# A change to a kernel

A Trainium2 kernel in Tile for eight cores. Each change is traced through the code before it is run; then its result is given, and at the end why.

## The inputs

From the reference program:

~~~python
D_MODEL = 1024
BATCH = 1
SEQ = 1024
DEPTH = 1
CHUNK = 64
D_MIX = D_MODEL
A_HEADS = 8
A_HEAD_DIM = 64
A_WIDTH = A_HEADS * A_HEAD_DIM
IDX_HEADS = 8
IDX_DIM = 32
TOPK_MAX = 256
B_HEADS = 4
B_KEY_DIM = 64
B_VAL_DIM = 128
B_WIDTH = B_HEADS * B_VAL_DIM
B_KEY_WIDTH = B_HEADS * B_KEY_DIM
GATE_RANK = 16
GATE_NORMALIZER = 16.0
N_BUCKETS = 32
MAX_DISTANCE = 128
D_FF = ((8 * D_MODEL + 3 * 256 - 1) // (3 * 256)) * 256
EPS = 1e-6
NEG = -1e30
SPLIT_SIZES = (
    A_WIDTH, A_WIDTH, A_WIDTH,
    IDX_HEADS * IDX_DIM, IDX_DIM, IDX_HEADS,
    B_KEY_WIDTH, B_KEY_WIDTH, B_WIDTH,
    GATE_RANK, B_WIDTH,
)
D_IN = sum(SPLIT_SIZES)
kernel_name = "hymba_dsa_gla_streaming_block"
_drawn_inputs = setup_float32
def setup_float32(seed: int = 0) -> dict:
    key = jax.random.key(0)
    ks = jax.random.split(key, 16)
    f32 = jnp.float32
    nrm = lambda k, shape, s: jax.random.normal(k, shape, f32) * s
    return {
        "x": nrm(ks[0], (BATCH, SEQ, D_MODEL), 1.0),
        "norm_mix": 1.0 + nrm(ks[1], (DEPTH, D_MODEL), 0.02),
        "w_in": nrm(ks[2], (DEPTH, D_MODEL, D_IN), D_MODEL ** -0.5),
        "w_gate_up": nrm(ks[3], (DEPTH, GATE_RANK, B_KEY_WIDTH), GATE_RANK ** -0.5),
        "b_gate": nrm(ks[4], (DEPTH, B_KEY_WIDTH), 0.01),
        "gla_norm": 1.0 + nrm(ks[5], (DEPTH, B_WIDTH), 0.02),
        "w_out": nrm(ks[6], (DEPTH, D_MIX, D_MODEL), D_MIX ** -0.5),
        "rel_bias": nrm(ks[7], (N_BUCKETS, A_HEADS), 0.2),
        "norm_ffn": 1.0 + nrm(ks[8], (DEPTH, D_MODEL), 0.02),
        "w_ffn_gate": nrm(ks[9], (DEPTH, D_MODEL, D_FF), D_MODEL ** -0.5),
        "w_ffn_up": nrm(ks[10], (DEPTH, D_MODEL, D_FF), D_MODEL ** -0.5),
        "w_ffn_down": nrm(ks[11], (DEPTH, D_FF, D_MODEL), D_FF ** -0.5),
        "norm_final": 1.0 + nrm(ks[12], (D_MODEL,), 0.02),
    }
def setup_float32(seed=0):
    import zlib
    import numpy as np
    out = dict(_drawn_inputs(seed))
    spreads = {}
    factors = {'b_gate': 8.0, 'gla_norm': 6.463, 'rel_bias': 4.689, 'norm_ffn': 4.352, 'norm_final': 2.89}
    for name, (base, spread) in spreads.items():
        noise = np.random.default_rng([zlib.crc32(name.encode()), seed]).standard_normal(out[name].shape)
        drawn = base * np.exp(spread * noise) if base else spread * noise
        out[name] = __import__('jax').numpy.asarray(drawn.astype(out[name].dtype))
    for name, factor in factors.items():
        out[name] = (out[name] * factor).astype(out[name].dtype)
    return out
def setup_inputs():
    return {k: jnp.asarray(v).astype(jnp.bfloat16) for k, v in setup_float32(0).items()}
~~~

## The kernel

This version passes the check below. Parts that the changes do not touch are left out, as marked.

~~~python
import math
from contextlib import ExitStack
import ml_dtypes
import numpy as np
import concourse.bass as bass
import concourse.tile as tile
from concourse import mybir
from concourse.libnrt import PhysicalAddress, get_dma_mask_from_physical, logical_to_physical_core_id
F32 = mybir.dt.float32
BF = mybir.dt.bfloat16
AF = mybir.ActivationFunctionType
ALU = mybir.AluOpType
AX = mybir.AxisListType
PSUM = bass.MemoryType.PSUM
NEG = -1e30
GROUP = [list(range(8))]
EPS = 1e-6
C_QA, C_KA, C_VA, C_QI, C_KI, C_WI, C_QB, C_KB, C_VB, C_GD, C_OG, C_END = (
    0, 512, 1024, 1536, 1792, 1824, 1832, 2088, 2344, 2856, 2872, 3384)
def input_shard_spec():
    return {"x": (None, ("core_a", "core_b", "hbm"), None)}
def _bucket(rel):
    n = np.abs(rel)
    nf = np.maximum(n, 1).astype(np.float32)
    large = 8 + (np.log(nf / np.float32(8)) / np.float32(math.log(16)) * np.float32(8)).astype(np.int32)
    return np.where(rel > 0, 16, 0) + np.where(n < 8, n, np.minimum(large, 15))
NR = 7
# ... lines 28 to 56 left out
def kernel(tc, ins, outs):
# ... lines 58 to 61 left out
    fl_d = nc.inline_tensor(fl_np, name="fl_const")
    w_in = ins["w_in"]
    V, S, G, T, SP = nc.vector, nc.scalar, nc.gpsimd, nc.tensor, nc.sync
    with ExitStack() as es:
        pool = es.enter_context(tc.tile_pool(name="p", bufs=1))
        wk2 = es.enter_context(tc.tile_pool(name="wk2", bufs=2))
        big = es.enter_context(tc.tile_pool(name="big", bufs=1))
        psa = es.enter_context(tc.tile_pool(name="psa", bufs=2, space=PSUM))
        psb = es.enter_context(tc.tile_pool(name="psb", bufs=4, space=PSUM))
        dram = es.enter_context(tc.tile_pool(name="dr", bufs=1, space=bass.MemoryType.DRAM))
        E_ = mybir.EngineType
        es.enter_context(tc.manual_schedule(engines={E_.PE, E_.Activation, E_.DVE, E_.Pool, E_.SP}))
        def sb(shape, dt, name):
            return pool.tile(shape, dt, name=name)
        def pa(name="pa"):
            return psa.tile([128, 1024], F32, name=name, tag="pa")
        def pb(name="pb"):
            return psb.tile([128, 512], F32, name=name, tag="pb")
        def pt(name="pt"):
            return psb.tile([128, 512], F32, name=name, tag="pb")[:].bitcast(BF).rearrange("p (k r) -> p k r", k=8)
        done = []
        def after(later, earlier):
            tc.add_manual_dep(later.ins, earlier.ins.name, mybir.DependencyInfo(mybir.DependencyClass.Sync, mybir.DependencyReason.DATA), reason="load order")
# ... lines 85 to 90 left out
        def rt(reg, shape, dt, name, at=None):
            n = 1
            for d in shape[1:]:
                n *= d
            nbytes = (n * (4 if dt == F32 else 2) + 31) // 32 * 32
            if at is not None:
                return big.tile(shape, dt, name=name, offset=at)
            t_ = big.tile(shape, dt, name=name, offset=cur[reg])
            cur[reg] += nbytes
            assert cur[reg] <= lim[reg], (reg, name, cur[reg] - lim[reg])
            return t_
        def load(out, in_, lag=4):
            d_ = SP.dma_start(out=out, in_=in_)
            if len(done) >= lag:
                after(d_, done[-lag])
            done.append(d_)
            return d_
        def small(out, in_):
            return SP.dma_start(out=out, in_=in_)
        woff = [A0]
        def win(c0, c1, name):
            n = c1 - c0
            t_ = big.tile([128, 8, n], BF, name=name, offset=woff[0])
            woff[0] += (8 * n * 2 + 31) // 32 * 32
            return t_, w_in[0, :, c0:c1].rearrange("(k p) c -> p k c", p=128)
        wz = sb([128, 512], BF, "wz")
        V.memset(wz[:].bitcast(F32), 0.0)
        def keep_hot(n, dst, dep=None):
            for i in range(n):
                m_ = T.matmul(dst, lhsT=wz[:, 0:128], rhs=wz[:], start=True, stop=True)
                if dep is not None and i == 0:
                    after(m_, dep)
        hot0 = pb("hot0")
        pid_t = T.partition_id()
        keep_hot(3, hot0[:])
        warm = sb([1, 2], F32, "warm")
        V.memset(warm[:, 0:1], 1.0)
        S.activation(out=warm[:, 1:2], in_=warm[:, 0:1], func=AF.Softplus)
        ident = sb([128, 128], BF, "ident")
        small(ident[:], id_d[:, 0:128])
        xt = sb([128, 1024], BF, "xt")
        small(xt[:], ins["x"][0, :, :])
        g8 = sb([8, 128], BF, "g8")
        small(g8[:], ins["norm_mix"][0, :].rearrange("(k p) -> k p", k=8))
        w_idx, src = win(C_QI, C_QB, "w_idx")
        small(w_idx[:], src)
        gx = sb([8, 128], BF, "gx")
        small(gx[0:8, :], ins["norm_ffn"][0, :].rearrange("(k p) -> k p", k=8))
        w_gd, src = win(C_GD, C_OG, "w_gd")
        small(w_gd[:], src)
        w_b, src_b = win(C_QB, C_VB, "w_b")
        load(w_b[:, 0:4, :], src_b[:, 0:4, :])
        nrow = sb([1, 1024], BF, "nrow")
        small(nrow[:], ins["norm_final"][:].unsqueeze(0))
        nlb = sb([128, 1024], BF, "nlb")
        wgu = sb([16, 256], BF, "wgu")
        small(wgu[:], ins["w_gate_up"][0, :, :])
        bgt = sb([1, 256], BF, "bgt")
        small(bgt[:], ins["b_gate"][0:1, :])
        oht = rt("B", [32, 384], BF, "oht")
        small(oht[:], oh_d[:, :])
        rbt = sb([32, 8], BF, "rbt")
        small(rbt[:], ins["rel_bias"][:, :])
        flip_ = sb([128, 128], BF, "flip_")
        small(flip_[:], id_d[:, 128:256])
        vmt = rt("E", [128, 1024], F32, "vmt")
        cft = sb([128, 385], F32, "cft")
        flt = sb([128, 88], F32, "flt")
        SP.dma_start(out=flt[:], in_=fl_d[bass.ds(SP.partition_id(), 1), :, :].rearrange("o p c -> (o p) c"))
        c16 = sb([128, 128], F32, "c16")
        def tables():
            G.iota(vmt[:], pattern=[[1, 1024]], base=0, channel_multiplier=0, allow_small_or_imprecise_dtypes=True)
            G.tensor_scalar(out=vmt[:], in0=vmt[:], scalar1=-2.0 ** -60, scalar2=None, op0=ALU.mult)
            G.tensor_tensor(out=vmt[:].rearrange("p (j c) -> p j c", j=8), in0=vmt[:].rearrange("p (j c) -> p j c", j=8), in1=flt[:, 68:76].unsqueeze(2).to_broadcast([128, 8, 128]), op=ALU.add)
            G.memset(vmt[0:64, 960:1024], NEG)
            G.memset(c16[:], -1.0 / 16)
            G.memset(cft[:, 384:385], -1.0 / 16)
            G.affine_select(out=cft[:, 0:128], in_=c16[:], pattern=[[1, 128]], base=0, channel_multiplier=-1, compare_op=ALU.is_ge, fill=0.0)
            G.affine_select(out=cft[:, 256:384], in_=c16[:], pattern=[[-1, 128]], base=-1, channel_multiplier=1, compare_op=ALU.is_ge, fill=0.0)
            G.tensor_copy(out=cft[:, 128:256], in_=cft[:, 0:128])
            G.tensor_scalar(out=cft[0:64, 128:256], in0=cft[0:64, 0:128], scalar1=1.0 / 16, scalar2=None, op0=ALU.add)
        kbuf = rt("C", [128, 15, 4, 128], BF, "kbuf")
        VB0 = cur["C"]
        vbuf = rt("C", [128, 15, 512], BF, "vbuf")
        kib = rt("C", [128, 15, 128], BF, "kib")
        nb = rt("D", [128, 8, 256], BF, "nb")
        D1 = cur["D"]
        qz = rt("E", [128, 8, 128], BF, "qz")
        gz = rt("C", [128, 3, 2, 128], BF, "gz")
        epsn = sb([128, 2], F32, "epsn")
        V.memset(epsn[:, 0:1], -0.5)
        V.memset(epsn[:, 1:2], 0.5)
        onesf = sb([128, 128], F32, "onesf")
        V.memset(onesf[:], 1.0)
# ... lines 185 to 190 left out
        G.memset(vbuf[:, 0:7, :].bitcast(F32), 0.0)
        def rstd_of(ss, n, name, eng=V, mul=1.0):
            r_ = sb(list(ss.shape), F32, name + "_r")
            eng.tensor_scalar(out=r_[:], in0=ss, scalar1=n * EPS, scalar2=mul, op0=ALU.add, op1=ALU.mult)
            G.tensor_tensor(out=r_[:], in0=r_[:], in1=epsn[:, 0:1].to_broadcast(list(ss.shape)), op=ALU.pow)
            return r_
# ... lines 197 to 199 left out
        for k in range(8):
            T.transpose(p1[k // 4][:, k % 4, :], xt[:, k * 128:(k + 1) * 128], ident[:])
        sq = rt("B", [128, 1024], BF, "sq")
        ss0 = sb([128, 1], F32, "ss0")
        scr = sb([128, 1024], BF, "scr")
        S.activation(out=sq[:], in_=xt[:], func=AF.Square, accum_out=ss0[:])
        gT = sb([128, 8], F32, "gT")
        V.tensor_copy(out=gT[:], in_=pgT[:, 0:8])
        xT = rt("B", [128, 8, 128], BF, "xT")
        def scale_g(q):
            V.tensor_tensor(out=xT[:, 4 * q:4 * q + 4, :], in0=p1[q][:, 0:4, :], in1=gT[:, 4 * q:4 * q + 4].unsqueeze(2).to_broadcast([128, 4, 128]), op=ALU.mult)
        scale_g(0)
        r0 = rstd_of(ss0[:], 1024, "r0")
        scale_g(1)
        dg = sb([128, 128], F32, "dg")
        V.tensor_scalar(out=dg[:], in0=ident[:], scalar1=r0[:, 0:1], scalar2=32.0, op0=ALU.mult, op1=ALU.mult)
        V.tensor_scalar(out=r0[:], in0=r0[:], scalar1=32.0, scalar2=None, op0=ALU.mult)
        hot0 = pb("hot0")
        keep_hot(2, hot0[:])
        pk = pb()
        for k in range(8):
            for c in range(4):
                T.matmul(pk[32 * c:32 * c + 32, 0:128], lhsT=w_idx[:, k, 256:288], rhs=xT[:, k, :], start=(k == 0), stop=(k == 7), tile_position=(0, 32 * c))
        prb = pb()
        T.matmul(prb[:, 0:128], lhsT=onesf[:], rhs=dg[:], start=True, stop=True)
        rb = sb([128, 128], F32, "rb")
        S.copy(out=rb[:], in_=prb[:, 0:128])
        kis = rt("B", [128, 128], BF, "kis")
        V.tensor_tensor(out=kis[:], in0=pk[:, 0:128], in1=rb[:], op=ALU.mult)
        dmy = sb([128, 4], F32, "dmy")
        S.copy(out=dmy[:, 0:1], in_=kis[:, 0:1])
        S.copy(out=dmy[:, 1:2], in_=dmy[:, 0:1])
        gate2 = S.copy(out=dmy[:, 2:3], in_=dmy[:, 1:2])
        after(load(w_b[:, 4:8, :], src_b[:, 4:8, :]), gate2)
        w_vb, src = win(C_VB, C_GD, "w_vb")
        for kk in (0, 4):
            load(w_vb[:, kk:kk + 4, :], src[:, kk:kk + 4, :])
        with tc.collective(replica_groups=GROUP, shared_outs=[kib[:, 7:15, :]], sems=1) as cc:
            (rs,) = cc.sems
            cc.remote_dma_broadcast_einops(kib[:, 7:15, :], kis[:], remote_sem=rs, repeat="R p f -> S p R f")
            hT = rt("B", [128, 8, 128], BF, "hT")
            G.tensor_tensor(out=hT[:], in0=xT[:], in1=rb[:].unsqueeze(1).to_broadcast([128, 8, 128]), op=ALU.mult)
            pq = pa()
            for t in range(2):
                for k in range(8):
                    T.matmul(pq[:, t * 128:(t + 1) * 128], lhsT=w_idx[:, k, t * 128:(t + 1) * 128], rhs=xT[:, k, :], start=(k == 0), stop=(k == 7))
            for k in range(8):
                T.matmul(pq[:, 256:264], lhsT=xT[:, k, :], rhs=w_idx[:, k, 288:296], start=(k == 0), stop=(k == 7))
            T.transpose(pgT[:, 8:16], gx[:], ident[0:8, 0:8])
            gxT = sb([128, 8], F32, "gxT")
            S.copy(out=gxT[:], in_=pgT[:, 8:16])
            tables()
            pgd = pb()
            for k in range(8):
                T.matmul(pgd[0:16, 0:128], lhsT=w_gd[:, k, :], rhs=xT[:, k, :], start=(k == 0), stop=(k == 7))
            pn = pb()
            T.matmul(pn[0:8, 0:384], lhsT=rbt[:], rhs=oht[:], start=True, stop=True)
            nbs = sb([8, 384], BF, "nbs")
            S.copy(out=nbs[:], in_=pn[0:8, 0:384])
            qT = rt("B", [128, 2, 128], BF, "qT")
            qT2 = rt("B", [128, 2, 128], BF, "qT2")
# ... lines 261 to 264 left out
            pz = pb()
            T.matmul(pz[:, 0:256], lhsT=gd[:], rhs=wgu[:], start=True, stop=False)
            T.matmul(pz[:, 0:256], lhsT=ones2[0:1, :], rhs=bgt[:], start=False, stop=True)
            sp = rt("B", [128, 256], F32, "sp")
            V.tensor_copy(out=qT2[:, :, 64:128], in_=qT[:, :, 64:128])
# ... lines 270 to 273 left out
            for h in range(4, 8):
                S.activation(out=dw[:, h, :], in_=ident[:], func=AF.Copy, scale=wi[:, 0, h // 4, h % 4:h % 4 + 1])
            S.activation(out=sp[:], in_=pz[:, 0:256], func=AF.Softplus, scale=-1.0)
            nbd = dram.tile([8, 384], BF, name="nbd")
            SP.dma_start(out=nbd[:], in_=nbs[:])
            w_k, src = win(C_KA, C_VA, "w_k")
            for kk in (0, 4):
                load(w_k[:, kk:kk + 4, :], src[:, kk:kk + 4, :])
            nbv = nbd[:]
            skew = bass.AP(nbv.tensor, nbv.offset, [[1, 128], [384, 8], [1, 256]])
            SP.dma_start(out=nb[:], in_=skew)
            w_v, src = win(C_VA, C_QI, "w_v")
            for kk in (0, 4):
                load(w_v[:, kk:kk + 4, :], src[:, kk:kk + 4, :])
            w_q, src = win(C_QA, C_KA, "w_q")
            for kk in (0, 4):
                load(w_q[:, kk:kk + 4, :], src[:, kk:kk + 4, :])
            w_og, src = win(C_OG, C_END, "w_og")
            for kk in (0, 4):
                load(w_og[:, kk:kk + 4, :], src[:, kk:kk + 4, :])
            glg = sb([128, 512], BF, "glg")
            load(glg[:], ins["gla_norm"][0, :].partition_broadcast(128))
            cc.wait_inc(rs, 16, acquire=[kib[:, 7:15, :]])
        kwin = rt("B", [128, 8, 128], BF, "kwin")
        V.tensor_copy(out=kwin[:], in_=kib[:, bass.ds(pid_v, 8), :])
        for h in range(4):
            V.tensor_scalar(out=dw[:, h, :], in0=ident[:], scalar1=wi[:, 0, h // 4, h % 4:h % 4 + 1], scalar2=None, op0=ALU.mult)
        hot0 = pb("hot0")
        keep_hot(2, hot0[:])
        x_ = [pb("x_"), pb("x_")]
        units = [(c, t, j) for c in range(2) for t in range(2) for j in range(4)]
        rls = [None] * 16
        rsum = sb([128, 16], F32, "rsum")
        rsw = sb([128, 16], F32, "rsw")
        def qk_pair(u):
            if u % 6 == 4:
                dst = [pb("pd")[:], pb("pd")[:]]
                if u == 4:
                    keep_hot(1, dst[0])
            else:
                d2 = pa("pd")
                dst = [d2[:, 0:512], d2[:, 512:1024]]
            for i in range(2):
                c, t, j = units[u + i]
                js = slice(32 * j, 32 * j + 32)
                kw = kwin[js, c * 4:c * 4 + 4, :].rearrange("p s k -> p (s k)")
                d_ = dst[i]
                if c == 0:
                    T.matmul(d_, lhsT=qT[js, t, :], rhs=kw, start=True, stop=True, tile_position=(32 * j, 0))
                else:
                    T.matmul(d_[:, 0:448], lhsT=qT[js, t, :], rhs=kw[:, 0:448], start=True, stop=True, tile_position=(32 * j, 0))
                    T.matmul(d_[:, 448:512], lhsT=qT2[js, t, :], rhs=kw[:, 448:512], start=True, stop=True, tile_position=(32 * j, 0))
            for i in range(2):
                rls[u + i] = rt("D", [128, 512], BF, f"rl{u + i}", at=D1 + ((u + i) % 8) * 1024)
                if (u % 6, i) in ((0, 0), (0, 1), (4, 0)):
                    S.activation(out=rls[u + i][:], in_=dst[i], func=AF.Relu, accum_out=rsum[:, u + i:u + i + 1])
                else:
                    V.tensor_scalar(out=rls[u + i][:], in0=dst[i], scalar1=0.0, scalar2=None, op0=ALU.max, op1=ALU.add, accum_out=rsum[:, u + i:u + i + 1])
        def add_unit(u):
            c, t, j = units[u]
            T.matmul(x_[c][:], lhsT=dw[:, 4 * t + j, :], rhs=rls[u][:], start=(t == 0 and j == 0), stop=(t == 1 and j == 3))
        ed = rt("B", [128, 256], F32, "ed")
        eb = rt("B", [128, 256], F32, "eb")
        ec = rt("B", [128, 256], F32, "ec")
        en = rt("B", [128, 256], F32, "en")
        dc = sb([128, 2], F32, "dc")
        qk_pair(0)
        qk_pair(2)
        qk_pair(4)
        for q, a_ in ([], [0, 2]), ([6], [1, 3]), ([8, 10], [4, 5, 6, 7]), ([12, 14], range(8, 16)):
            for u in q:
                qk_pair(u)
            for u in a_:
                add_unit(u)
        s12 = sb([128, 4], F32, "s12")
        jv = rt("D", [128, 1024], BF, "jv", at=D1 + 8320)
        ja = rt("D", [128, 1024], BF, "ja", at=D1 + 10368)
        xs = vmt
        me = sb([128, 2], F32, "me")
        mm = sb([128, 2], F32, "mm")
        def stats(c):
            S.activation(out=ja[:, c * 512:(c + 1) * 512], in_=x_[c][:], func=AF.Square, accum_out=s12[:, 2 + c:3 + c])
        def to_sbuf(c):
            cs = slice(c * 512, (c + 1) * 512)
            V.tensor_tensor(out=xs[:, cs], in0=x_[c][:], in1=vmt[:, cs], op=ALU.add)
        stats(0)
        to_sbuf(0)
        V.tensor_tensor_reduce(out=rsw[:], in0=rsum[:], in1=wi[:].rearrange("p c t j -> p (c t j)"), op0=ALU.mult, op1=ALU.add, scale=1.0, scalar=0.0, accum_out=s12[:, 0:1])
        stats(1)
        sg_ = sb([128, 1], F32, "sg_")
        wrr = sb([128, 3 * NR + 1, 2], F32, "wrr")
        wr = wrr[:, 0:NR + 1, :]
        ws = wrr[:, NR + 1:2 * NR + 1, :]
        wd = wrr[:, 2 * NR + 1:3 * NR + 1, :]
        tb = sb([128, 2], F32, "tb")
        pa_ = sb([128, 1], F32, "pa_")
        pb_ = sb([128, 1], F32, "pb_")
        cA = sb([128, 1], F32, "cA")
        cB = sb([128, 1], F32, "cB")
        S.activation(out=dmy[:, 3:4], in_=dmy[:, 2:3], func=AF.Exp, scale=0.0)
        V.tensor_tensor(out=me[:, 0:1], in0=s12[:, 0:1], in1=flt[:, 8:9], op=ALU.mult)
        V.tensor_tensor(out=sg_[:], in0=me[:, 0:1], in1=me[:, 0:1], op=ALU.mult)
        V.tensor_scalar(out=mm[:], in0=flt[:, 16:18], scalar1=me[:, 0:1], scalar2=None, op0=ALU.mult)
        V.scalar_tensor_tensor(out=me[:, 1:2], in0=s12[:, 2:3], scalar=s12[:, 3:4], in1=flt[:, 9:10], op0=ALU.add, op1=ALU.mult)
        V.tensor_scalar(out=sg_[:], in0=me[:, 1:2], scalar1=sg_[:, 0:1], scalar2=0.0, op0=ALU.subtract, op1=ALU.max)
        G.tensor_tensor(out=sg_[:], in0=sg_[:], in1=epsn[:, 1:2], op=ALU.pow)
        to_sbuf(1)
        V.scalar_tensor_tensor(out=tb[:], in0=flt[:, 13:15], scalar=sg_[:, 0:1], in1=mm[:], op0=ALU.mult, op1=ALU.add)
        V.tensor_scalar(out=wrr[:].rearrange("p n c -> p (n c)"), in0=flt[:, 24:24 + 2 * (3 * NR + 1)], scalar1=sg_[:, 0:1], scalar2=None, op0=ALU.mult)
        pc = pa("pc")
        T.matmul(pc[:, 0:256], lhsT=cft[:, 256:384], rhs=sp[:], start=True, stop=True)
        for t in range(2):
            T.matmul(pc[:, 768 + t:769 + t], lhsT=sp[:, t * 128:(t + 1) * 128], rhs=cft[:, 384:385], start=True, stop=True)
        T.matmul(pc[:, 256:512], lhsT=cft[:, 0:128], rhs=sp[:], start=True, stop=True)
        T.matmul(pc[:, 512:768], lhsT=cft[:, 128:256], rhs=sp[:], start=True, stop=True)
        def proj(w, n, out):
            for k in range(8):
                T.matmul(out, lhsT=hT[:, k, :], rhs=w[:, k, 0:n], start=(k == 0), stop=(k == 7))
        def projT(w, out):
            for t in range(4):
                for k in range(8):
                    T.matmul(out[:, t * 128:(t + 1) * 128], lhsT=w[:, k, t * 128:(t + 1) * 128], rhs=hT[:, k, :], start=(k == 0), stop=(k == 7))
        def h_pre():
            st_["qk"], st_["vb"] = pb(), pb()
            proj(w_b, 512, st_["qk"][:])
            proj(w_vb, 512, st_["vb"][:])
        def h0():
            S.activation(out=ed[:], in_=pc[:, 0:256], func=AF.Exp)
            S.activation(out=dc[:], in_=pc[:, 768:770], func=AF.Exp)
            S.activation(out=eb[:], in_=pc[:, 256:512], func=AF.Exp)
            G.tensor_copy(out=sts[:, 256:258], in_=dc[:])
            G.tensor_tensor(out=sts[:, 258:260], in0=dc[:], in1=sts[:, 256:258], op=ALU.subtract)
            st_["k"] = pb()
            projT(w_k, st_["k"])
        def h1():
            S.copy(out=kb[:], in_=st_["qk"][:, 256:512])
            S.mul(out=qb[:], in_=st_["qk"][:, 0:256], mul=0.125)
            S.activation(out=ec[:], in_=pc[:, 512:768], func=AF.Exp)
            G.tensor_tensor(out=kd[:], in0=kb[:], in1=ed[:], op=ALU.mult)
            G.tensor_tensor(out=g4[:, 0, :], in0=qb[:], in1=eb[:], op=ALU.mult)
        def h2():
            S.copy(out=vb[:], in_=st_["vb"][:])
            G.tensor_tensor(out=g4[:, 1, :], in0=qb[:], in1=ec[:], op=ALU.mult)
            pS = pb()
            st_["S"] = pS
            for h in range(4):
                T.matmul(pS[(h % 2) * 64:(h % 2) * 64 + 64, (h // 2) * 128:(h // 2) * 128 + 128], lhsT=kd[:, h * 64:(h + 1) * 64], rhs=vb[:, h * 128:(h + 1) * 128], start=True, stop=True)
            st_["v"] = pb()
            proj(w_v, 512, st_["v"][:])
        def h3():
            S.copy(out=sts[:, 0:256], in_=st_["S"][:, 0:256])
            S.copy(out=ks[:], in_=st_["k"][:].rearrange("p (t r) -> p t r", t=4))
            st_["q"] = pb()
            projT(w_q, st_["q"])
        def q_half(half):
            S.mul(out=qz[:].rearrange("p (t e) r -> p t e r", e=2)[half * 64:(half + 1) * 64, :, half, :],
                  in_=st_["q"][half * 64:(half + 1) * 64, :].rearrange("p (t r) -> p t r", t=4), mul=0.125)
        def h4():
            st_["vs"] = S.copy(out=vs[:], in_=st_["v"][:])
            S.activation(out=en[:], in_=pc[:, 512:768], func=AF.Exp, scale=-1.0)
            st_["og"] = pb()
            proj(w_og, 512, st_["og"][:])
        def h5():
            q_half(0)
            q_half(1)
            p5 = pt()
            st_["p5"] = p5
            for a in range(3):
                for t in range(2):
                    T.transpose(p5[:, a * 2 + t, :], g4[:, a, t * 128:(t + 1) * 128], ident[:])
        def h6():
            S.copy(out=gz[:], in_=st_["p5"][:, 0:6, :].rearrange("p (a t) r -> p a t r", a=3))
        def h_end():
            st_["att"] = pa()
            for h in range(4):
                o_ = (h % 2) * 512 + (h // 2) * 128
                e = slice((h % 2) * 64, (h % 2) * 64 + 64)
                T.matmul(st_["att"][:, o_:o_ + 128], lhsT=gz[e, 2, h // 2, :], rhs=gz[e, 1, h // 2, :], start=True, stop=True, tile_position=((h % 2) * 64, 0))
            S.copy(out=att0[:].rearrange("p (t e) r -> p t e r", e=2), in_=st_["att"][:].rearrange("p (e x) -> p e x", e=2)[:, :, 0:256].rearrange("p e (t r) -> p t e r", t=2))
        st_ = {}
        qb = rt("B", [128, 256], F32, "qb")
# ... lines 455 to 467 left out
        def probe(i):
            st_["probe"] = V.tensor_scalar(out=jv[:], in0=xs[:], scalar1=tb[:, 0:1], scalar2=None, op0=ALU.is_ge, op1=ALU.add, accum_out=cA[:])
            S.activation(out=ja[:], in_=xs[:], func=AF.Sign, bias=tb[:, 1:2], accum_out=cB[:])
        base = [sb([128, 2], F32, f"base{i}") for i in range(2)]
        def rounds(i, hook):
            probe(i)
            V.tensor_tensor(out=base[i % 2][:], in0=tb[:], in1=wd[:, i, :], op=ALU.add)
            if hook:
                hook()
            if i == 5:
                keep_hot(4, hot2[:, 0:512], st_["probe"])
            V.tensor_scalar(out=pa_[:], in0=cB[:], scalar1=-512.5, scalar2=None, op0=ALU.is_ge)
            V.scalar_tensor_tensor(out=pb_[:], in0=cA[:], scalar=255.5, in1=pa_[:], op0=ALU.is_ge, op1=ALU.add)
            V.scalar_tensor_tensor(out=tb[:], in0=ws[:, i, :], scalar=pb_[:, 0:1], in1=base[i % 2][:], op0=ALU.mult, op1=ALU.add)
        hot2 = pa("hot2")
        h_pre()
        KV = [kbuf[:, 7:15, :, :], vbuf[:, 7:15, :]]
# ... lines 485 to 492 left out
        with tc.collective(replica_groups=GROUP, shared_outs=KV + [str_[:]], sems=2) as cc:
# ... lines 494 to 502 left out
            d0 = dm[:, 0, 0:7, :]
            G.tensor_scalar(out=d0, in0=str_[:, 1:8, 256:258], scalar1=-1.0, scalar2=None, op0=ALU.add)
            G.tensor_tensor(out=d0, in0=d0, in1=str_[:, 1:8, 258:260], op=ALU.add)
            G.tensor_tensor(out=d0, in0=d0, in1=flt[:, 1:8].unsqueeze(2).to_broadcast([128, 7, 2]), op=ALU.mult)
            G.tensor_scalar(out=d0, in0=d0, scalar1=1.0, scalar2=None, op0=ALU.add)
            G.tensor_tensor(out=dm[:, 1, 0:7, :], in0=dm[:, 0, 0:7, :], in1=dm[:, 0, 1:8, :], op=ALU.mult)
            G.tensor_tensor(out=dm[:, 2, 0:7, :], in0=dm[:, 1, 0:7, :], in1=dm[:, 1, 2:9, :], op=ALU.mult)
            G.tensor_tensor(out=dm[:, 0, 0:7, :], in0=dm[:, 2, 0:7, :], in1=dm[:, 2, 4:11, :], op=ALU.mult)
            G.tensor_tensor(out=cj[:], in0=dm[:, 0, 0:7, :], in1=flt[:, 0:7].unsqueeze(2).to_broadcast([128, 7, 2]), op=ALU.mult)
            G.affine_select(out=dcj[:], in_=cj[:].rearrange("p j t -> p (j t)").unsqueeze(2).to_broadcast([128, 14, 128]), pattern=[[0, 14], [1, 128]], base=0, channel_multiplier=-1, compare_op=ALU.is_equal, fill=0.0)
            cc.wait_inc(rkv, inc, acquire=KV)
            rounds(5, h5)
            rounds(6, h6)
        cur["A"] = A0
        w_o = rt("A", [128, 8, 1024], BF, "w_o")
        src = ins["w_out"][0, :, :].rearrange("(k p) c -> p k c", p=128)
        for kk in range(0, 8, 2):
            d_ = load(w_o[:, kk:kk + 2, :], src[:, kk:kk + 2, :])
            if kk == 0:
                after(d_, st_["vs"])
        cnt = sb([128, 1], F32, "cnt")
        hi = sb([128, 2], F32, "hi")
        V.scalar_tensor_tensor(out=hi[:, 0:1], in0=wr[:, NR, 0:1], scalar=3.5, in1=tb[:, 0:1], op0=ALU.mult, op1=ALU.add)
        V.tensor_scalar(out=hi[:, 1:2], in0=hi[:, 0:1], scalar1=-1.0, scalar2=None, op0=ALU.mult)
        st_["cnt"] = V.tensor_scalar(out=jv[:], in0=xs[:], scalar1=hi[:, 0:1], scalar2=2.0 * NEG, op0=ALU.is_gt, op1=ALU.mult)
        S.activation(out=ja[:], in_=xs[:], func=AF.Sign, bias=hi[:, 1:2], accum_out=cnt[:])
        h_end()
        oab = sb([128, 1024], BF, "oab")
# ... lines 531 to 534 left out
        G.tensor_scalar(out=ix[:], in0=cnt[:], scalar1=-0.5, scalar2=-257.0, op0=ALU.mult, op1=ALU.add)
        G.tensor_scalar(out=ix[:], in0=ix[:], scalar1=0.0, scalar2=7.0, op0=ALU.max, op1=ALU.min)
        G.tensor_scalar(out=oh8[:], in0=flt[:, 80:88], scalar1=ix[:, 0:1], scalar2=4.0 * NEG, op0=ALU.is_lt, op1=ALU.mult)
        G.affine_select(out=att[:], in_=att0[:], pattern=[[0, 4], [1, 128]], base=0, channel_multiplier=-1, compare_op=ALU.is_ge, fill=0.0)
        def gla_state(pq_):
            for t in range(2):
                for j in range(7):
                    T.matmul(pq_[:, t * 128:(t + 1) * 128], lhsT=dcj[:, 2 * j + t, :], rhs=str_[:, j, t * 128:(t + 1) * 128], start=(j == 0), stop=(j == 6))
            for e in range(2):
                er = slice(e * 64, e * 64 + 64)
                S.copy(out=stb[:].rearrange("p (t e) v -> p t e v", e=2)[er, :, e, :], in_=pq_[er, 0:256].rearrange("p (t v) -> p t v", t=2))
            S.activation(out=oe[:], in_=st_["og"][:], func=AF.Tanh, scale=0.5)
            S.activation(out=oe[:], in_=oe[:], func=AF.Copy, bias=1.0)
            S.copy(out=og[:], in_=st_["og"][:])
            G.tensor_tensor(out=og[:], in0=oe[:], in1=og[:], op=ALU.mult)
        def gla_out(pob):
            for h in range(4):
                T.matmul(pob[:, h * 128:(h + 1) * 128], lhsT=att[:, h, :], rhs=vb[:, h * 128:(h + 1) * 128], start=True, stop=False)
                T.matmul(pob[:, h * 128:(h + 1) * 128], lhsT=gz[:, 0, h // 2, :], rhs=stb[:, h, :], start=False, stop=True)
            S.copy(out=obs[:], in_=pob[:])
            G.tensor_tensor(out=og[:], in0=obs[:], in1=og[:], op=ALU.mult)
            G.tensor_tensor(out=og[:], in0=og[:], in1=glg[:], op=ALU.mult)
        def gla_norm():
            for h in range(4):
                V.scalar_tensor_tensor(out=ja[:, h * 128:(h + 1) * 128], in0=obs[:, h * 128:(h + 1) * 128], scalar=1.0, in1=obs[:, h * 128:(h + 1) * 128], op0=ALU.mult, op1=ALU.mult, accum_out=oss[:, h:h + 1])
            orr = rstd_of(oss[:], 128, "orr", G, 1.0 / 32)
            G.tensor_tensor(out=oab[:, 512:1024].rearrange("p (h d) -> p h d", h=4), in0=og[:].rearrange("p (h d) -> p h d", h=4),
                            in1=orr[:].unsqueeze(2).to_broadcast([128, 4, 128]), op=ALU.mult)
        hot3 = pb("hot3")
        lgs, prs = [None] * 8, [None] * 8
        def logits(h):
            ps = pa()
            lgs[h] = ps
            for c in range(2):
                T.matmul(ps[:, c * 512:(c + 1) * 512], lhsT=qz[:, h, :], rhs=kbuf[:, bass.ds(pid_t + 4 * c, 4), h // 2, :], start=True, stop=(c == 0))
            T.matmul(ps[:, 768:1024], lhsT=flip_[:], rhs=nb[:, h, :], start=False, stop=True)
# ... lines 571 to 587 left out
        def masked_max(h):
            ps = lgs[h]
            V.tensor_tensor_reduce(out=ps[:], in0=ps[:], in1=madd[:], op0=ALU.add, op1=ALU.min, scale=-1.0, scalar=3e38, accum_out=mx[:, h:h + 1])
        def exps(h):
            prs[h] = rt("D", [128, 1024], BF, f"pr{h}", at=D1 + (h % 2) * 2048)
            S.activation(out=prs[h][:], in_=lgs[h][:], func=AF.Exp, bias=mx[:, h:h + 1], scale=-1.0, accum_out=den[:, h:h + 1])
        def flip_p(h, dst):
            for s in range(8):
                T.transpose(dst[:, s, :], prs[h][:, s * 128:(s + 1) * 128], ident[:])
        def evac_p(src, na):
            if na == 2:
                prT = [wk2.tile([128, 6, 128], BF, name="prT"), wk2.tile([128, 2, 128], BF, name="prU")]
            else:
                prT = [rt("D", [128, 8 - na, 128], BF, f"prT{na}", at=D1 + 4096 + na * 512), None]
            if na == 4:
                prT[1] = rt("D", [128, 4, 128], BF, "prU4", at=D1 + 7168)
            if na:
                S.copy(out=prT[1][:], in_=src[:, 8 - na:8, :])
            V.tensor_copy(out=prT[0][:], in_=src[:, 0:8 - na, :])
            return [prT[0][:, s, :] for s in range(8 - na)] + [prT[1][:, s, :] for s in range(na)]
        def weighted(h, prT):
            for s in range(8):
                T.matmul(po[:, h * 64:(h + 1) * 64], lhsT=prT[s], rhs=vbuf[:, bass.ds(pid_t + s, 1), h * 64:(h + 1) * 64], start=(s == 0), stop=(s == 7))
        def heads_out(h0, h1):
            V.tensor_tensor(out=oab[:, h0 * 64:h1 * 64].rearrange("p (h d) -> p h d", d=64), in0=po[:, h0 * 64:h1 * 64].rearrange("p (h d) -> p h d", d=64),
                            in1=rden[:, h0:h1].unsqueeze(2).to_broadcast([128, h1 - h0, 64]), op=ALU.mult)
        def o_flip(ks_, dst):
            for i, k in enumerate(ks_):
                T.transpose(dst[:, i, :], oab[:, k * 128:(k + 1) * 128], ident[:])
        oTs = [None] * 8
        def o_evac(ks_, src):
            t_ = sb([128, len(ks_), 128], BF, f"oT{ks_[0]}")
            S.copy(out=t_[:], in_=src[:, 0:len(ks_), :])
            for i, k in enumerate(ks_):
                oTs[k] = t_[:, i, :]
        def x_in(c):
            T.matmul(pm[c][:], lhsT=ident[:], rhs=xt[:, c * 512:(c + 1) * 512], start=True, stop=False)
        def o_mm1(c, ks_, last=False):
            for k in ks_:
                T.matmul(pm[c][:], lhsT=oTs[k], rhs=w_o[:, k, c * 512:(c + 1) * 512], start=False, stop=(last and k == ks_[-1]))
        def o_mm(ks_):
            o_mm1(0, ks_)
            o_mm1(1, ks_)
# ... lines 631 to 634 left out
        exps(0)
        prT = [None] * 8
        units = [(c, k) for k in (4, 5, 6, 7) for c in (0, 1)]
        def unit():
            c, k = units.pop(0)
            o_mm1(c, [k])
# ... lines 641 to 676 left out
        V.tensor_copy(out=prs7[0][:], in_=pp[:, 0:4, :])
        S.copy(out=prs7[1][:], in_=p7[:, 0:4, :])
        prT[7] = [prs7[i][:, s, :] for i in range(2) for s in range(4)]
        weighted(5, prT[5])
# ... lines 681 to 693 left out
        o_mm([2])
        o_mm1(0, [3], True)
        o_mm1(1, [3], True)
        cur["D"] = D1
        ss1 = sb([128, 2], F32, "ss1")
# ... lines 699 to 705 left out
        def square(c):
            S.activation(out=scr[:, c * 512:(c + 1) * 512], in_=pm[c][:], func=AF.Square, accum_out=ss1[:, c:c + 1])
        def h2_copy(q):
            (S.copy if q > 1 else V.tensor_copy)(out=h2[q][:], in_=pm[q // 2][:, (q % 2) * 256:(q % 2 + 1) * 256])
        def h2_flip(q):
            for k in range(2):
                T.transpose(ph[q][:, k, :], h2[q][:, k * 128:(k + 1) * 128], ident[:])
        def h2_scale(q):
            V.tensor_tensor(out=h2T[q][:], in0=ph[q][:, 0:2, :], in1=gxT[:, 2 * q:2 * q + 2].unsqueeze(2).to_broadcast([128, 2, 128]), op=ALU.mult)
# ... lines 715 to 717 left out
        for c in range(2):
            T.matmul(h2n[c], lhsT=ones2[0:1, :], rhs=nrow[:, c * 512:(c + 1) * 512], start=True, stop=True)
            if c == 0:
                h2_flip(0)
# ... lines 722 to 728 left out
        r1 = rstd_of(ss1[:, 0:1], 1024, "r1")
        V.tensor_scalar(out=r1[:], in0=r1[:], scalar1=32.0, scalar2=None, op0=ALU.mult)
        S.activation(out=dmy[:, 3:4], in_=r1[:], func=AF.Silu)
        for c in range(2):
            V.tensor_copy(out=x1[:, c * 512:(c + 1) * 512], in_=pm[c][:])
# ... lines 734 to 736 left out
        for c in range(11):
            w_ = rt("A" if c < 4 else "B" if c < 10 else "E", [128, 8, 512], BF, f"gu{c}")
            load(w_[:, :, 0:256], ins["w_ffn_gate"][0, :, c * 256:(c + 1) * 256].rearrange("(k p) c -> p k c", p=128), lag=4)
            load(w_[:, :, 256:512], ins["w_ffn_up"][0, :, c * 256:(c + 1) * 256].rearrange("(k p) c -> p k c", p=128), lag=4)
            gut.append(w_)
        for c in range(11):
            wdt.append(big.tile([128, 2, 1024], BF, name=f"wd{c}", offset=C0 + c * 4096))
        for c, a_, b_ in [(c, 0, 1024) for c in range(9)] + [(9, 0, 512), (10, 0, 512), (9, 512, 1024), (10, 512, 1024)]:
            load(wdt[c][:, :, a_:b_], ins["w_ffn_down"][0, c * 256:(c + 1) * 256, a_:b_].rearrange("(k p) c -> p k c", p=128), lag=4)
        aT = rt("D", [128, 22, 128], BF, "aT")
        acts = [None] * 11
        def flip(c):
            p8 = pt()
            for f in range(2):
                T.transpose(p8[:, f, :], acts[c][:, f * 128:(f + 1) * 128], ident[:])
            S.copy(out=aT[:, 2 * c:2 * c + 2, :], in_=p8[:, 0:2, :])
        for c in range(11):
            pg = pb()
# ... lines 755 to 758 left out
            sg = wk2.tile([128, 256], F32, name="sg")
            S.activation(out=sg[:], in_=pg[:, 0:256], func=AF.Silu, scale=r1[:, 0:1])
            if c in (1, 2):
                S.copy(out=nlb[:, (c - 1) * 512:c * 512], in_=h2n[c - 1])
            acts[c] = wk2.tile([128, 256], BF, name="act")
            V.scalar_tensor_tensor(out=acts[c][:], in0=pg[:, 256:512], scalar=r1[:, 0:1], in1=sg[:], op0=ALU.mult, op1=ALU.mult)
        S.activation(out=dmy[:, 2:3], in_=dmy[:, 3:4], func=AF.Sqrt, scale=0.0)
        cols = [(0, 512), (512, 896), (896, 1024)]
        py = [pb("py")[:], pb("py")[:, 0:384], pa("py")[:, 0:128]]
        def down(c, f):
            T.matmul(py[c], lhsT=aT[:, f, :], rhs=wdt[f // 2][:, f % 2, cols[c][0]:cols[c][1]], start=(f == 0), stop=(f == 21))
        cur["A"] = A0
        parts = [(1,), (2,), (3,), (4,), (5,), (6,), (7,)]
        ya = [[rt("A", [128, len(g_), b_ - a_], BF, f"ya{g_[0]}_{a_}") for a_, b_ in cols] for g_ in parts]
        ra = [rt("A", [128, len(g_)], F32, f"ra{g_[0]}") for g_ in parts]
        grp = [(t, t + 1) for t in range(8)]
        yo = [rt("A", [128, b_ - a_, 1024], BF, f"yo{a_}") for a_, b_ in grp]
        x2 = rt("A", [128, 1024], F32, "x2")
        ym = [rt("A", [128, b_ - a_], BF, f"ym{a_}") for a_, b_ in cols]
        for g in range(len(parts)):
            for c in range(3):
# ... lines 780 to 785 left out
        def send(order, late, r_):
            for arm in tc.SwitchCoreId([E_.Pool]):
                rank, node = arm.logical % 8, arm.node_id_4
                phys = [logical_to_physical_core_id(arm.logical - rank + q, node, trn_type="TRN2") for q in range(8)]
                to0 = [get_dma_mask_from_physical(p_, phys[0]) for p_ in phys]
                dst = PhysicalAddress.from_phys(phys[0])
                if rank:
                    g, i = [(g_, p_.index(rank)) for g_, p_ in enumerate(parts) if rank in p_][0]
                    for c in (order if rank < 4 else late):
                        out, in_ = (ra[g][:, i:i + 1], r_[:]) if c == "r" else (ya[g][c][:, i, :], ym[c][:])
                        cc.remote_dma(out, in_, remote_sem=rs[g], pid=dst.pnc, routing_id=dst.rid, dma_engine_mask=to0[rank])
                else:
                    cc.wait_entry_barrier(synchronizes=sum(sent, []))
                    for g, ranks in enumerate(parts):
                        cc.wait_inc(rs[g], 4 * sum(bin(to0[q]).count("1") for q in ranks), acquire=sent[g])
        ss2 = sb([128, 4], F32, "ss2")
        def residual(c):
            cs = slice(*cols[c])
            V.tensor_tensor(out=x2[:, cs], in0=py[c], in1=x1[:, cs], op=ALU.add)
            S.activation(out=scr[:, cs], in_=x2[:, cs], func=AF.Square, accum_out=ss2[:, c:c + 1])
        def gain(c, eng):
            eng.tensor_tensor(out=ym[c][:], in0=x2[:, slice(*cols[c])], in1=nlb[:, slice(*cols[c])], op=ALU.mult)
        for f in range(14):
            if f == 10:
                flip(10)
            for c in range(3):
                down(c, f)
        for c in range(3):
            for f in range(14, 22):
                down(c, f)
        residual(0)
        gain(0, V)
        V.tensor_scalar(out=ss2[:, 3:4], in0=ss2[:, 0:1], scalar1=1.0 / 1024, scalar2=EPS, op0=ALU.mult, op1=ALU.add)
        residual(1)
        residual(2)
        gain(1, V)
        V.scalar_tensor_tensor(out=ss2[:, 3:4], in0=ss2[:, 1:2], scalar=1.0 / 1024, in1=ss2[:, 3:4], op0=ALU.mult, op1=ALU.add)
        gain(2, V)
        r2 = sb([128, 1], F32, "r2")
        S.activation(out=r2[:], in_=ss2[:, 2:3], func=AF.Sqrt, scale=1.0 / 1024, bias=ss2[:, 3:4])
        V.reciprocal(out=r2[:], in_=r2[:])
        send([0, 1, 2, "r"], ["r", 1, 0, 2], r2)
        es2.close()
        o_v = outs[0][0, :, :].rearrange("(r p) f -> p r f", r=8)
        for g, (a_, b_) in enumerate(grp):
            for t in range(a_, b_):
                i = t - a_
                if t:
                    h, j = [(g_, p_.index(t)) for g_, p_ in enumerate(parts) if t in p_][0]
                for c, (c0, c1) in enumerate(cols):
                    src = ya[h][c][:, j, :] if t else ym[c][:]
                    sc = ra[h][:, j:j + 1] if t else r2[:, 0:1]
                    if c == (1 if t < 2 else 0):
                        S.activation(out=yo[g][:, i, c0:c1], in_=src, func=AF.Copy, scale=sc)
                    else:
                        V.tensor_scalar(out=yo[g][:, i, c0:c1], in0=src, scalar1=sc, scalar2=None, op0=ALU.mult)
            SP.dma_start(out=o_v[:, a_:b_, :], in_=yo[g][:])
~~~

## The check

Each version is built for the chip and then run in the instruction-level simulator with its race detector on. The run must end, and the outputs must be finite and agree with the reference within bounds. A version can fail by a data race, a semaphore race, a deadlock, NaN or inf, wrong values, a read of memory that it has not written, or a refusal by the build. The simulator fills memory that was never written with NaN and refuses most reads of bytes that still belong to an earlier tile. Tile gives a tile its slot at its first write; tiles of one tag take their slots in the order in which the code first writes them, while other ready work may be reordered; a deadlock over slots is found when the kernel is built.

## Change 1, to the kernel above

~~~diff
--- before.py
+++ after.py
@@ -126,10 +126,13 @@
         warm = sb([1, 2], F32, "warm")
         V.memset(warm[:, 0:1], 1.0)
         S.activation(out=warm[:, 1:2], in_=warm[:, 0:1], func=AF.Softplus)
+        vmt = rt("E", [128, 1024], F32, "vmt")
+        G.iota(vmt[:], pattern=[[1, 1024]], base=0, channel_multiplier=0, allow_small_or_imprecise_dtypes=True)
+        S.mul(out=vmt[:], in_=vmt[:], mul=-2.0 ** -60)
+        xt = sb([128, 1024], BF, "xt")
+        small(xt[:], ins["x"][0, :, :])
         ident = sb([128, 128], BF, "ident")
         small(ident[:], id_d[:, 0:128])
-        xt = sb([128, 1024], BF, "xt")
-        small(xt[:], ins["x"][0, :, :])
         g8 = sb([8, 128], BF, "g8")
         small(g8[:], ins["norm_mix"][0, :].rearrange("(k p) -> k p", k=8))
         w_idx, src = win(C_QI, C_QB, "w_idx")
@@ -140,6 +143,7 @@
         small(w_gd[:], src)
         w_b, src_b = win(C_QB, C_VB, "w_b")
         load(w_b[:, 0:4, :], src_b[:, 0:4, :])
+        load(w_b[:, 4:6, :], src_b[:, 4:6, :])
         nrow = sb([1, 1024], BF, "nrow")
         small(nrow[:], ins["norm_final"][:].unsqueeze(0))
         nlb = sb([128, 1024], BF, "nlb")
@@ -153,14 +157,11 @@
         small(rbt[:], ins["rel_bias"][:, :])
         flip_ = sb([128, 128], BF, "flip_")
         small(flip_[:], id_d[:, 128:256])
-        vmt = rt("E", [128, 1024], F32, "vmt")
         cft = sb([128, 385], F32, "cft")
         flt = sb([128, 88], F32, "flt")
         SP.dma_start(out=flt[:], in_=fl_d[bass.ds(SP.partition_id(), 1), :, :].rearrange("o p c -> (o p) c"))
         c16 = sb([128, 128], F32, "c16")
         def tables():
-            G.iota(vmt[:], pattern=[[1, 1024]], base=0, channel_multiplier=0, allow_small_or_imprecise_dtypes=True)
-            G.tensor_scalar(out=vmt[:], in0=vmt[:], scalar1=-2.0 ** -60, scalar2=None, op0=ALU.mult)
             G.tensor_tensor(out=vmt[:].rearrange("p (j c) -> p j c", j=8), in0=vmt[:].rearrange("p (j c) -> p j c", j=8), in1=flt[:, 68:76].unsqueeze(2).to_broadcast([128, 8, 128]), op=ALU.add)
             G.memset(vmt[0:64, 960:1024], NEG)
             G.memset(c16[:], -1.0 / 16)
@@ -227,10 +228,8 @@
         kis = rt("B", [128, 128], BF, "kis")
         V.tensor_tensor(out=kis[:], in0=pk[:, 0:128], in1=rb[:], op=ALU.mult)
         dmy = sb([128, 4], F32, "dmy")
-        S.copy(out=dmy[:, 0:1], in_=kis[:, 0:1])
-        S.copy(out=dmy[:, 1:2], in_=dmy[:, 0:1])
-        gate2 = S.copy(out=dmy[:, 2:3], in_=dmy[:, 1:2])
-        after(load(w_b[:, 4:8, :], src_b[:, 4:8, :]), gate2)
+        gate2 = S.copy(out=dmy[:, 0:1], in_=kis[:, 0:1])
+        after(load(w_b[:, 6:8, :], src_b[:, 6:8, :]), gate2)
         w_vb, src = win(C_VB, C_GD, "w_vb")
         for kk in (0, 4):
             load(w_vb[:, kk:kk + 4, :], src[:, kk:kk + 4, :])
@@ -299,7 +298,7 @@
         for h in range(4):
             V.tensor_scalar(out=dw[:, h, :], in0=ident[:], scalar1=wi[:, 0, h // 4, h % 4:h % 4 + 1], scalar2=None, op0=ALU.mult)
         hot0 = pb("hot0")
-        keep_hot(2, hot0[:])
+        keep_hot(1, hot0[:])
         x_ = [pb("x_"), pb("x_")]
         units = [(c, t, j) for c in range(2) for t in range(2) for j in range(4)]
         rls = [None] * 16
@@ -308,8 +307,6 @@
         def qk_pair(u):
             if u % 6 == 4:
                 dst = [pb("pd")[:], pb("pd")[:]]
-                if u == 4:
-                    keep_hot(1, dst[0])
             else:
                 d2 = pa("pd")
                 dst = [d2[:, 0:512], d2[:, 512:1024]]
@@ -325,7 +322,7 @@
                     T.matmul(d_[:, 448:512], lhsT=qT2[js, t, :], rhs=kw[:, 448:512], start=True, stop=True, tile_position=(32 * j, 0))
             for i in range(2):
                 rls[u + i] = rt("D", [128, 512], BF, f"rl{u + i}", at=D1 + ((u + i) % 8) * 1024)
-                if (u % 6, i) in ((0, 0), (0, 1), (4, 0)):
+                if (u % 6, i) in ((2, 0), (2, 1), (4, 0)):
                     S.activation(out=rls[u + i][:], in_=dst[i], func=AF.Relu, accum_out=rsum[:, u + i:u + i + 1])
                 else:
                     V.tensor_scalar(out=rls[u + i][:], in0=dst[i], scalar1=0.0, scalar2=None, op0=ALU.max, op1=ALU.add, accum_out=rsum[:, u + i:u + i + 1])
@@ -337,12 +334,8 @@
         ec = rt("B", [128, 256], F32, "ec")
         en = rt("B", [128, 256], F32, "en")
         dc = sb([128, 2], F32, "dc")
-        qk_pair(0)
-        qk_pair(2)
-        qk_pair(4)
-        for q, a_ in ([], [0, 2]), ([6], [1, 3]), ([8, 10], [4, 5, 6, 7]), ([12, 14], range(8, 16)):
-            for u in q:
-                qk_pair(u)
+        for q, a_ in ((0, []), (2, []), (4, [0, 2]), (6, [1]), (8, [3, 5]), (10, [4, 6]), (12, [8, 7]), (14, [9, 11, 10, 12, 14, 13, 15])):
+            qk_pair(q)
             for u in a_:
                 add_unit(u)
         s12 = sb([128, 4], F32, "s12")
@@ -370,7 +363,7 @@
         pb_ = sb([128, 1], F32, "pb_")
         cA = sb([128, 1], F32, "cA")
         cB = sb([128, 1], F32, "cB")
-        S.activation(out=dmy[:, 3:4], in_=dmy[:, 2:3], func=AF.Exp, scale=0.0)
+        S.activation(out=dmy[:, 3:4], in_=dmy[:, 0:1], func=AF.Exp, scale=0.0)
         V.tensor_tensor(out=me[:, 0:1], in0=s12[:, 0:1], in1=flt[:, 8:9], op=ALU.mult)
         V.tensor_tensor(out=sg_[:], in0=me[:, 0:1], in1=me[:, 0:1], op=ALU.mult)
         V.tensor_scalar(out=mm[:], in0=flt[:, 16:18], scalar1=me[:, 0:1], scalar2=None, op0=ALU.mult)
@@ -805,13 +798,13 @@
             S.activation(out=scr[:, cs], in_=x2[:, cs], func=AF.Square, accum_out=ss2[:, c:c + 1])
         def gain(c, eng):
             eng.tensor_tensor(out=ym[c][:], in0=x2[:, slice(*cols[c])], in1=nlb[:, slice(*cols[c])], op=ALU.mult)
-        for f in range(14):
+        for f in range(18):
             if f == 10:
                 flip(10)
             for c in range(3):
                 down(c, f)
         for c in range(3):
-            for f in range(14, 22):
+            for f in range(18, 22):
                 down(c, f)
         residual(0)
         gain(0, V)
~~~

### Trace

1. Hunks in order.
   - `vmt = rt("E", ...)`, its `G.iota` and the scaling move ahead of the loads. The scaling becomes `S.mul` in place on [128,1024] F32. `xt` is loaded before `ident`.
   - A new load of `w_b[:, 4:6, :]` joins the `done` list.
   - `tables()` loses the iota and the scaling of `vmt`.
   - `dmy` copies shrink from three to one; `gate2` is now the copy into column 0, and the gated load covers `w_b[:, 6:8, :]`.
   - `keep_hot(2, hot0[:])` becomes 1, and the `u == 4` warm matmul on `dst[0]` (tag pb) goes.
   - The Relu split moves ScalarE from `u % 6 == 0` to `u % 6 == 2`.
   - The `qk_pair`/`add_unit` schedule is rewritten; it touches tags pa and pb, `rls` at `D1 + ((u+i)%8)*1024`, and `x_[0]`, `x_[1]`.
   - The Exp warm reads `dmy[:, 0:1]`.
   - The down loop splits at 18 rather than 14, over `py`, `aT`, `wdt`.

2. `vmt` placement. `rt` is defined before the new line. Between the new and old places only `win` tiles (from `woff`), `oht` in "B" and `pool` tiles are created, so `cur["E"]` is the same and `qz` still follows `vmt`. What changes is that these bytes are now written early. Could a tile that was dead before `tables()` share them? The printed short-lived tiles before that point sit in "B" (`sq`, `xT`, `kis`) or in `pool`; the region bounds are in left-out lines 85 to 90 and cannot be summed. No printed tile but `qz`, which follows `vmt`, uses "E" in that interval.

3. `vmt` values and order. G writes the integers 0..1023, S multiplies by -2^-60, then `tables()` on G adds `flt[:, 68:76]` and memsets `vmt[0:64, 960:1024]`. The chain crosses G to S to G. Each is a tracked access of one tile, so the S read waits for the iota and the G add waits for S. The Trainium skill's ScalarE page gives `func(scale * in + bias)` with fp32 compute, so a power of two times an integer below 1024 is exact; 1023 * 2^-60 is far above subnormal range. SBUF in and out is legal for ScalarE. The values equal those that `G.tensor_scalar` made.

4. Does `S.mul` block S in a ring? It waits only for the iota, whose sole inputs are immediates, and no printed earlier instruction on G depends on S. S then goes on to the Square of `xt`. No ring forms. `xt` before `ident` changes only load order; the transposes read both tiles and wait on both.

5. `w_b` pieces. Written are 0:4, 4:6 and 6:8, which make 8 with no overlap; `proj(w_b, 512, ...)` reads k = 0..7. The lag rule: the first load finds `done` empty, 4:6 finds length 1, 6:8 finds 2, `w_vb` kk=0 finds 3, kk=4 finds 4 and waits on `done[-4]`, the first load. Each `after` names an earlier DMA on the same SP queue, so it points backwards everywhere, later loads included. These waits are on semaphores, not on queue order, which the Trainium skill's DMA page says does not order completion.

6. The gate. `gate2 = S.copy(out=dmy[:, 0:1], in_=kis[:, 0:1])` needs `kis`, which needs `pk` and `rb`. Those need `w_idx`, `xt`, `ident` and `g8`, all issued on SP before the gated load. SP stalls at that load but nothing upstream of `gate2` sits behind it. No cycle.

7. Who reads `dmy[:, 1:2]` and `dmy[:, 2:3]` now that their writes are gone? The Exp warm used column 2 and now reads column 0, written by `gate2`; `scale=0.0` on finite `kis` gives exp(0). It writes column 3. Later `dmy[:, 3:4]` is rewritten by Silu from `r1`, and the Sqrt line reads column 3 and writes column 2. No printed read of columns 1 or 2 remains; a read in left-out lines cannot be seen.

8. Coverage of the new schedule. Adds run: 0,2 | 1 | 3,5 | 4,6 | 8,7 | 9,11,10,12,14,13,15. That is all sixteen, once each. Is every operand made first? add 0,2 after qk 4 (pairs 0..5 exist); 1 after qk 6; 3,5 after qk 8; 4,6 after qk 10; 8,7 after qk 12; the rest after qk 14. Yes.

9. Accumulation flags. For `x_[0]` the order is 0,2,1,3,5,4,6,7: `start` falls on u=0, first, and `stop` on u=7, last. For `x_[1]` it is 8,9,11,10,12,14,13,15: `start` on 8, first; `stop` on 15, last. Add 8 comes before add 7, so two groups are open together. The Trainium skill's PSUM page says `first_mm` clears the 2 KiB bank of the output; each `x_` is its own [128,512] F32 tile, 2048 bytes, one bank, so 8 does not clear the bits of `x_[0]`.

10. Reuse of `rls` bytes, eight places.
    - qk 8 writes places 0,1 over rls 0,1: adds 0 and 1 are earlier in the code.
    - qk 10 writes 2,3 over rls 2,3: add 2 after qk 4, add 3 after qk 8.
    - qk 12 writes 4,5 over rls 4,5: add 5 after qk 8, add 4 after qk 10.
    - qk 14 writes 6,7 over rls 6,7: add 6 after qk 10, add 7 after qk 12.

    The tightest is place 7, where `add_unit(7)` is the very last item before `qk_pair(14)`. Every old reader precedes its new writer in the code, so the writer waits and no wait points forward.

11. PSUM slots. pa (two slots): u=0, 2, 6, 8, 12, 14; u=6 and u=8 wait for the slots that the reads of u=0 and u=2 free. Those reads depend only on earlier PE work. pb (four slots): u=4 takes two, then `x_[0]` at add 0, then two for u=10, then `x_[1]` at add 8. At u=10 only `x_[0]` must stay; u=4's tiles end with their Relu reads. Add 8 then needs one of the remaining slots. At most `x_[0]`, `x_[1]` and two `pd` are needed together, which is four. No slot ring.

12. Relu split. u=2, 8, 14 go to S for both halves; u=4, 10 give S i=0 and V i=1; u=0, 6, 12 go to V. In the mixed case the two `pd` tiles are separate banks, so the collision of the PSUM page does not arise. Each engine writes its own `rsum` column; all sixteen are written before `tensor_tensor_reduce` reads them. Both branches compute max(x,0) and its sum.

13. Warm matmuls. `hot0` is never read for a value; one matmul still writes it. The removed write on `dst[0]` was overwritten by the u=4 matmul with `start=True`.

14. Down loop. f runs 0..17 for three columns, then 18..21 per column: 22 terms each, `start` at f=0, `stop` at f=21. `flip(10)` still runs at f=10 and writes `aT` rows 20,21, ahead of f=20. f up to 17 uses `wdt[0..8]`, rows of `aT` up to 17 (flips 0..8); the calls for c<10 lie in left-out lines, ahead of this loop. `flip(9)` feeds 18,19, also read later than before in the first loop's terms: f=14..17 are merely reordered. `py` has three banks in separate tiles, so interleaving clears nothing. `residual(c)` reads after its own last term.

15. Weighing. No fault was found. The riskiest new access is rls 14,15 over places 6,7, closed by `(12, [8, 7])` standing before `(14, ...)`, together with the flag order of step 9. The early write of `vmt` and the dropped `dmy` columns rest partly on unseen lines. The forecast is that the version passes.

Verdict before the run: it passes the check (chance of passing: 88 in 100).

### Result

The version passed the check.

## Why change 1 passed

A near version read memory that it had not written, or went out of bounds:

~~~text
concourse.bass_interp.WorkerFailure: Worker process crashed during simulation: 1 (exit code 1), 2 (exit code 1), 3 (exit code 1), 4 (exit code 1), 5 (exit code 1), 6 (exit code 1), 7 (exit code 1), 8 (exit code 1)
Worker 1 raised RuntimeError: Attempt to read data for sbuf tensor dmy_249 (id: 44) accessed memory that's uninitialized
(The other workers' errors are in this exception's `raised`, and on stderr.)
~~~

From that version to this one:

~~~diff
--- before.py
+++ after.py
@@ -364,5 +364,5 @@
         cA = sb([128, 1], F32, "cA")
         cB = sb([128, 1], F32, "cB")
-        S.activation(out=dmy[:, 3:4], in_=dmy[:, 2:3], func=AF.Exp, scale=0.0)
+        S.activation(out=dmy[:, 3:4], in_=dmy[:, 0:1], func=AF.Exp, scale=0.0)
         V.tensor_tensor(out=me[:, 0:1], in0=s12[:, 0:1], in1=flt[:, 8:9], op=ALU.mult)
         V.tensor_tensor(out=sg_[:], in0=me[:, 0:1], in1=me[:, 0:1], op=ALU.mult)
~~~

The change leaves `dmy` with fewer written columns. The passing kernel filled columns 0, 1 and 2 by a chain of `S.copy` calls, and its Exp warm-up read `dmy[:, 2:3]`. After the change only `gate2 = S.copy(out=dmy[:, 0:1], in_=kis[:, 0:1])` writes before the Exp, so column 0 alone holds data.

The line that keeps this right is `S.activation(out=dmy[:, 3:4], in_=dmy[:, 0:1], func=AF.Exp, scale=0.0)`. The near version differs in that one operand, `dmy[:, 2:3]`. All eight of its workers crashed, and the one error printed, worker 1's, reads "Attempt to read data for sbuf tensor dmy_249 (id: 44) accessed memory that's uninitialized". In the printed code nothing writes column 2 before that read; its one remaining printed writer is the much later Sqrt.

`scale=0.0` does not excuse the read: the operand is still fetched, and the message shows the simulator refusing unwritten bytes. That rule comes from the stated check and the message.

The later Sqrt reads column 3, which the Exp and then the Silu have written. The other risks close as well: each `add_unit` that reads an `rls` place stands before the `qk_pair` that rewrites it, and each `x_` bank gets `start` first and `stop` last.

On a chip. No chip run of this version is shown, and a pass in the simulator leaves that open.

The trace in hindsight. The forecast was right. Step 7 decided it: it asked who still reads columns 1 and 2 and found the Exp moved to column 0, written by `gate2`. Step 10 is false in "the tightest is place 7, where `add_unit(7)` is the very last item before `qk_pair(14)`": the list is `(12, [8, 7])`, so that ordering is right, but place 1 is equally tight, with `add_unit(1)`, alone in `(6, [1])`, directly before `qk_pair(8)`; uniqueness is the wrong part. Step 5's "Each `after` names an earlier DMA on the same SP queue" holds only for the lag waits inside `load`: the waits on `gate2` and on `st_["vs"]` name ScalarE copies. Steps 2, 7 and 14 leaned on left-out lines; the pass settles for the simulator that no hidden line reads `dmy` columns 1 or 2 unwritten.

To carry over. When a change removes writes to some columns of a scratch tile, list every later read of those columns, including warm-up instructions whose value is multiplied by zero, and name the remaining write that precedes each.
